# A change to a kernel

A Trainium2 kernel in raw Bass. Each change is traced through the code before it is run; then its result is given, and at the end why.

## The inputs

From the reference program:

~~~python
D_MODEL = 1024
BATCH = 1
SEQ = 2048
DEPTH = 1
D_MIX = D_MODEL
D_LRU = D_MIX // 2
D_HY = D_MIX - D_LRU
LRU_HEADS = 8
LRU_HEAD_DIM = D_LRU // LRU_HEADS
LRU_CONV = 4
LRU_C = 8.0
HY_ORDER = 2
HY_CONV = 3
HY_BANDS = 16
HY_EMB = 2 * HY_BANDS + 1
HY_FFN = 64
HY_FAST_DECAY_PCT = 0.3
HY_SLOW_DECAY_PCT = 1.5
HY_DECAY_TARGET = 1e-2
D_IN = 2 * D_LRU + (HY_ORDER + 1) * D_HY
N_GROUPS = 4
EXPERTS_PER_GROUP = 8
N_EXPERTS = N_GROUPS * EXPERTS_PER_GROUP
TOP_K = 2
D_EXPERT = D_MODEL // 2
MOE_BLOCK = 128
EPS = 1e-6
kernel_name = "hybrid_lru_hyena_hmoe_encoder"
~~~

The reference program's inputs, by name, type and shape:

~~~text
x: float32 [1, 2048, 1024]
norm_mix_g: float32 [1, 1024]
w_in: float32 [1, 1024, 2560]
lru_conv_w: float32 [1, 4, 512]
lru_conv_b: float32 [1, 512]
lru_wr_f: float32 [1, 8, 64, 64]
lru_br_f: float32 [1, 512]
lru_wi_f: float32 [1, 8, 64, 64]
lru_bi_f: float32 [1, 512]
lru_lambda_f: float32 [1, 512]
lru_wr_b: float32 [1, 8, 64, 64]
lru_br_b: float32 [1, 512]
lru_wi_b: float32 [1, 8, 64, 64]
lru_bi_b: float32 [1, 512]
lru_lambda_b: float32 [1, 512]
hy_conv_w: float32 [1, 3, 1536]
hy_conv_b: float32 [1, 1536]
hy_filt_w1: float32 [1, 33, 64]
hy_filt_b1: float32 [1, 64]
hy_filt_freq1: float32 [1, 64]
hy_filt_w2: float32 [1, 64, 64]
hy_filt_b2: float32 [1, 64]
hy_filt_freq2: float32 [1, 64]
hy_filt_w3: float32 [1, 64, 2048]
hy_skip: float32 [1, 2, 512]
grp_norm_lru_g: float32 [1, 512]
grp_norm_hy_g: float32 [1, 512]
w_out: float32 [1, 1024, 1024]
norm_ffn_g: float32 [1, 1024]
router_group_w: float32 [1, 1024, 4]
router_group_b: float32 [1, 4]
router_expert_w: float32 [1, 1024, 32]
router_expert_b: float32 [1, 32]
exp_w1: float32 [1, 32, 1024, 512]
exp_w3: float32 [1, 32, 1024, 512]
exp_w2: float32 [1, 32, 512, 1024]
norm_final_g: float32 [1024]
~~~

## The kernel

This version passes the check below. Parts that the changes do not touch are left out, as marked.

~~~python
import math
from contextlib import ExitStack
import numpy as np
import concourse.bass as bass
from concourse import mybir
from concourse.bass import ds
P = 128
SEQ, D = 2048, 1024
CH = 512
KC = D // P
CT = CH // P
NCHUNK = SEQ // 512
EPS = 1e-6
N = 2 * SEQ
R = 64
N1, N2 = P, N // P
HALF = N1 // 2
PAIRS = N2 // 2
NT = 16
N_GROUPS, PER_GROUP = 4, 8
N_EXP = N_GROUPS * PER_GROUP
D_EXP = 512
N_BLOCKS = SEQ * 2 // P + N_EXP
LEAD = 2
N_SLOTS = (LEAD + N_BLOCKS) * P
IDX_COLS = LEAD + N_BLOCKS + 2
F32, F16, I32 = mybir.dt.float32, mybir.dt.float16, mybir.dt.int32
# ... lines 28 to 31 left out
    def __init__(self, eng, sem, base=0):
        self.eng, self.sem, self.base, self.n = eng, sem, base, 0
# ... lines 34 to 37 left out
BASE = 16
# ... lines 39 to 55 left out
def in_place(nc, ctx, name, shape):
    offset = -(-nc.sbuf_base // 32) * 32
    low = ctx.enter_context(nc.sbuf_tensor(f"{name}_lo", shape, F32R))
    return low, nc.alloc_sbuf_tensor_at(f"{name}_raw", shape, F32, offset=offset)
def norm_and_filters(nc, dram, h_hi, h_lo, X, invn, ident, kst_out, marks):
    GROUPS = 4
# ... lines 62 to 65 left out
    with ExitStack() as ctx:
        sb = lambda name, shape, dt=F32: ctx.enter_context(nc.sbuf_tensor(name, shape, dt))
        sem = PhaseSemaphores(nc, ctx)
        feats_in, vec_in, w2_in, gain_in, ident_in, f_in = (sem(n, 0) for n in ("feats_in", "vec_in", "w2_in", "gain_in", "ident_in", "f_in"))
        x_in, dec_in = [sem(f"x_in{g}", 0) for g in range(GROUPS)], [sem(f"dec_in{s}", 0) for s in range(4)]
# ... lines 71 to 84 left out
        gain = sb("gain", [P, D])
# ... lines 86 to 97 left out
        pair = lambda name: ctx.enter_context(nc.psum_tensor(name, [P, 2, CH], F32))
        pk, pa = [pair("fk0"), pair("fk1")], [pair("fp0"), pair("fp1")]
        flat = [pk[n // 2][:, n % 2, :] for n in range(4)]
        junk = pa[1].rearrange("p a n -> p (a n)")
        per = NT // GROUPS
        FIRST = 6
        order = [*range(1, N2), 0]
# ... lines 105 to 157 left out
        def _(pe):
# ... lines 159 to 177 left out
            def generate(j):
                if j >= 2:
                    pe.wait_ge(k_ready, j - 1)
                for o in range(2):
                    for h in range(2):
                        rows, out = slice(R * h, R * h + R), slice(R * (h ^ o), R * (h ^ o) + R)
# ... lines 184 to 216 left out
        def _(act):
            for g in range(GROUPS):
                act.dma_start(X[:, g * per:(g + 1) * per, :], x_t[:, g * per:(g + 1) * per, :]).then_inc(x_in[g], 16)
            def square(first, last):
                for i in range(first, last):
                    if i % per == 0:
                        act.wait_ge(x_in[i // per], 16)
                    if i:
                        act.wait_ge(squares, i)
                    act.activation(junk, X[:, i, :], ACT.Square, accum_out=ssq[:, i:i + 1]).then_inc(squares, 1)
            def root(n):
# ... lines 228 to 330 left out
Q_CONV_W, Q_CONV_B, Q_BR, Q_BI, Q_LAM = 0, 4, (5, 7), (6, 8), (9, 10)
Q_HW, Q_HB, Q_GA, N_Q = 11, 20, 23, 25
Q_EXP = (25, 26)
def project_and_lru(nc, dram, h_hi, h_lo, invn, ident, ps, kst_out, marks):
    with ExitStack() as ctx:
        sb = lambda name, shape, dt=F32: ctx.enter_context(nc.sbuf_tensor(name, shape, dt))
        sem = PhaseSemaphores(nc, ctx)
# ... lines 338 to 341 left out
        exp_ready, tanh_ready, sqrt_ready, scanned, y_ready, y_out = (
# ... lines 343 to 358 left out
        I, Q = [spread_out.rearrange("p b l g n -> p (b l g n)"), hc[:, 1, :]], tst.rearrange("p t n -> p (t n)")
# ... lines 360 to 378 left out
        after = lambda f, n=3: 4 * f + n + 1
# ... lines 380 to 387 left out
        marks.update(weighed=weighed, xraw=xraw, WG=WG, fs=fs, mm_done=mm_done, evac=evac, tr_evac=tr_evac, xc_ready=xc_ready, sa_out=sa_out,
                     gates_done=after(gate_place[CT - 1] + 3), projected=after(place["g", CT - 1]),
                     last_chunk=lambda n: after(place["g", CT - 1], n))
        block = yield
        @block.sync
        def _(sp):
# ... lines 394 to 401 left out
            def store_y(c):
                sp.wait_ge(y_ready, c + 1)
                sp.dma_start(dram["YT"][:, :, c, :].rearrange("t p n -> p t n"), Q.rearrange("p (t n) -> p t n", n=P)).then_inc(y_out, 16)
            rows = [("lru_conv_w", Q_CONV_W), ("lru_conv_b", Q_CONV_B), ("lru_br_f", 5), ("lru_bi_f", 6),
# ... lines 406 to 449 left out
        def _(pe):
            def project(j):
                f, s = place[TILES[j]], j % 2
                pe.wait_ge(w_low, j + 1)
                for n in range(NCHUNK):
                    at_least(pe, evac, after(f - 1, n))
                    out = pj[n].rearrange("p (t q) -> p t q", q=P)
                    for k in range(KC):
                        cols = slice(k * P, k * P + P)
                        hi, lo = h_hi[:, 4 * n:4 * n + 4, cols], h_lo[:, 4 * n:4 * n + 4, cols]
# ... lines 460 to 475 left out
            def gate_quarters(c):
                pe.wait_ge(xc_ready, c + 1)
                pe.wait_ge(wg_in, 16 * 8 * (c + 1))
                for kind in range(2):
                    for n in range(NCHUNK):
# ... lines 481 to 483 left out
                        for d in range(2):
                            for h in range(2):
                                rows, out = halves[h], halves[h ^ d]
# ... lines 487 to 631 left out
        def _(dve):
# ... lines 633 to 676 left out
            def gate_result(c):
                by_row = lambda a: a.rearrange("p (n q) -> p n q", n=HALF)
                for n in range(NCHUNK):
                    rows = slice(n * HALF // NCHUNK, (n + 1) * HALF // NCHUNK)
# ... lines 681 to 743 left out
def conv(nc, dram, h_at, ps, kst_out, marks):
    with ExitStack() as ctx:
        sb = lambda name, shape, dt=F32: ctx.enter_context(nc.sbuf_tensor(name, shape, dt))
        sem = PhaseSemaphores(nc, ctx)
# ... lines 748 to 758 left out
        at = lambda name, shape, offset, dt=F32: nc.alloc_sbuf_tensor_at(name, shape, dt, offset=offset)
# ... lines 760 to 858 left out
        def _(pe):
# ... lines 860 to 883 left out
            def inverse(n):
# ... lines 885 to 936 left out
        def _(act):
# ... lines 938 to 948 left out
            def high(k):
                if k % 2 == 0:
                    act.wait_ge(wo_in[k // 2], 16)
                act.activation(w_hi[:, k, :], w_raw[:, k, :], ACT.Copy, scale=gAB[:, k // 4, k % 4:k % 4 + 1]).then_inc(w_high, 1)
# ... lines 953 to 962 left out
            for l in range(NT):
# ... lines 964 to 967 left out
                act.activation(spread_out[:, c % 3, l % 2 * 2, :], (pz, *pk)[l % 3][:, 0, :], ACT.Copy).then_inc(a_act, 1)
# ... lines 969 to 982 left out
        def _(dve):
# ... lines 984 to 1000 left out
            def low(k):
                dve.wait_ge(w_high, k + 1)
                dve.scalar_tensor_tensor(out=w_lo[:, k, :], in0=w_raw[:, k, :], scalar=gAB[:, k // 4, k % 4:k % 4 + 1], in1=w_hi[:, k, :].bitcast(F32),
                                         op0=ALU.mult, op1=ALU.subtract).then_inc(w_low, 1)
# ... lines 1005 to 1038 left out
    B, Inv = np.zeros((HALF, 2, N2, 2, N2)), np.zeros((HALF, 2, N2, 2, N2))
# ... lines 1040 to 1072 left out
def output_projection(nc, dram, ident, marks):
    NL = N_GROUPS + N_EXP
    with ExitStack() as ctx:
        sb = lambda name, shape, dt=F32: ctx.enter_context(nc.sbuf_tensor(name, shape, dt))
        sem = PhaseSemaphores(nc, ctx)
        stage_in, gate_in = [sem(f"stage5_in{s}", 0) for s in range(3)], [sem(f"gate5_in{s}", 0) for s in range(2)]
        y_in, x_in = [sem(f"y_in{s}", 0) for s in range(4)], [sem(f"x5_in{s}", 0) for s in range(2)]
# ... lines 1080 to 1089 left out
        LG, tables, next_phase = yield sem
# ... lines 1091 to 1093 left out
        X2 = sb("X2", [P, 4, D])
        rw, both = sb("rw", [P, KC, R]), sb("both", [P, NL])
        rb = sb("rb", [P, NL])
        gain = sb("gain_ffn", [P, D])
# ... lines 1098 to 1104 left out
        junk = sb("junk5", [P, D])
        st = sb("st5", [P, 2, 12])
        bank = lambda name: ctx.enter_context(nc.psum_tensor(name, [P, 512], F32))
# ... lines 1108 to 1115 left out
        def at_least(eng, s, count):
            if count > 0:
                eng.wait_ge(s, count)
        @block.sync
        def _(sp):
# ... lines 1121 to 1130 left out
            def load_x(t):
                at_least(sp, x2_ready, 2 * t - 2)
                for g in range(2):
                    sp.dma_start(xt[HALF * g:HALF * g + HALF, t % 2, :], x_t[t, g]).then_inc(x_in[t % 2], 16)
# ... lines 1135 to 1165 left out
            sp.wait_ge(table_in, 16 * len(tables))
        @block.gpsimd
        def _(pool):
            def order_quarters(t):
                pool.wait_ge(h_ready, t + 1)
                at_least(pool, h_out, 16 * t)
                pool.tensor_copy(h_quarters[:, :, :, :], h[:, t % 2, :].rearrange("p (q a k) -> p q k a", q=4, k=KC)).then_inc(quartered, 1)
# ... lines 1173 to 1185 left out
        def _(pe):
            def collect(t):
                pe.wait_ge(stage_in[t // 2 % 3], 16 * (t // 6) + 16)
                at_least(pe, zb_split, t)
                for g in range(2):
                    rows = slice(g * HALF, g * HALF + HALF)
# ... lines 1192 to 1212 left out
            def logits(n, tiles=slice(0, 2)):
# ... lines 1214 to 1217 left out
                for k in range(KC):
                    rows = slice(k % 2 * R, k % 2 * R + R)
# ... lines 1220 to 1266 left out
        def _(act):
            def first_half(t):
# ... lines 1269 to 1271 left out
                act.activation(sq[:, s, :], yt[:, t % 4, :], ACT.Square).then_inc(sq_ready, 1)
                at_least(act, projB, 2 * t - 2)
                act.activation(y_hi[:, s, 0, :], yt[:, t % 4, :], ACT.Copy).then_inc(ya_round, 1)
            def second_half(t):
# ... lines 1276 to 1280 left out
                act.activation(junk[:, 0:CH], z[:, s, :], ACT.Square, accum_out=st[:, s, 8:9]).then_inc(z_squared, 1)
                act.wait_ge(z_turned, t + 1)
                act.activation(y_hi[:, s, 1, :], pz[:, :], ACT.Copy).then_inc(zb_round, 1)
            def turned(t):
                for b in range(2):
                    act.wait_ge(tr, 2 * t + b + 1)
                    at_least(act, lg_mm, t // 2)
                    act.activation(hT[:, 4 * b:4 * b + 4, t % 2, :], by_k(pt[b]), ACT.Copy).then_inc(hT_ready, 1)
                act.wait_ge(quartered, t + 1)
                act.dma_start(dram["H2"][t * P:t * P + P, :], h_quarters.rearrange("p q k a -> p (q k a)")).then_inc(h_out, 16)
            def copy_logits(n):
                act.wait_ge(lg_mm, n + 1 + n // (NT // 2 - 1))
                at_least(act, folded, n)
                act.activation(lgS[:, :], lgT, ACT.Copy).then_inc(lg_copied, 1)
            first_half(0)
            second_half(0)
            for t in range(NT):
                s, q = t % 2, t % 4
                act.wait_ge(ms_inv, t + 1)
                act.activation(st[:, s, 4:6], st[:, s, 2:4], ACT.Sqrt).then_inc(rms_ready, 1)
# ... lines 1301 to 1308 left out
                act.dma_start(dram["X2"][t], X2[:, q, :]).then_inc(x2_out[q], 16)
                at_least(act, s2_ready, t)
                act.wait_ge(z_squared, min(t + 2, NT))
                act.activation(junk[:, :], X2[:, q, :], ACT.Square, accum_out=st[:, s, 9:10]).then_inc(s2_ready, 1)
                act.wait_ge(ms2_inv, t + 1)
                act.activation(st[:, s, 7:8], st[:, s, 6:7], ACT.Sqrt).then_inc(rs2, 1)
# ... lines 1315 to 1320 left out
        def _(dve):
            def add_bias(n):
                dve.wait_ge(folded, n + 1)
                dve.tensor_tensor(LG[:, 2 * n:2 * n + 2, :], pl, rb[:, :].unsqueeze(1).broadcast_to([P, 2, NL]), ALU.add).then_inc(lg_ready, 1)
# ... lines 1325 to 1331 left out
            def split_a(t):
# ... lines 1333 to 1335 left out
                dve.tensor_tensor(y_lo[:, s, 0, :], yt[:, t % 4, :], y_hi[:, s, 0, :].bitcast(F32), ALU.subtract).then_inc(ya_split, 1)
            def split_b(t):
                s = t % 2
                dve.wait_ge(zb_round, t + 1)
                dve.tensor_tensor(y_lo[:, s, 1, :], pz[:, :], y_hi[:, s, 1, :].bitcast(F32), ALU.subtract).then_inc(zb_split, 1)
# ... lines 1341 to 1343 left out
            for t in range(NT):
# ... lines 1345 to 1349 left out
                dve.tensor_scalar(st[:, s, 0:1], psq[:, 0:1], 1.0 / CH, EPS, ALU.mult, ALU.add).then_inc(ms, 1)
                dve.wait_ge(ms, t + 1)
                dve.reciprocal(st[:, s, 2:4], st[:, s, 0:2]).then_inc(ms_inv, 1)
# ... lines 1353 to 1355 left out
                dve.wait_ge(x_in[s], 32 * (t // 2) + 32)
# ... lines 1357 to 1377 left out
                dve.tensor_scalar(st[:, s, 10:11], st[:, s, 9:10], 1.0 / D, EPS, ALU.mult, ALU.add).then_inc(ms2, 1)
                dve.wait_ge(ms2, t + 1)
                dve.reciprocal(st[:, s, 6:7], st[:, s, 10:11]).then_inc(ms2_inv, 1)
# ... lines 1381 to 1385 left out
                dve.scalar_tensor_tensor(out=h[:, s, :], in0=X2[:, q, :], scalar=st[:, s, 7:8],
                                         in1=gain[:, :], op0=ALU.mult, op1=ALU.mult).then_inc(h_ready, 1)
            add_bias(NT // 2 - 1)
        yield
def route(nc, marks):
    NL = N_GROUPS + N_EXP
    FAR = 99.0
    with ExitStack() as ctx:
        sem = PhaseSemaphores(nc, ctx)
        steps, e_ready, exp_done, M_ready, counted = (sem(n) for n in ("r_steps", "e_ready", "exp_done", "M_ready", "counted"))
        place_ready, idx_mm, hit = sem("place_ready"), sem("idx_mm"), sem("hit")
        row_ready, col_ready, weight_mm = sem("row_ready"), sem("col_ready"), sem("weight_mm")
# ... lines 1398 to 1404 stand in the diff
            cursor[where] = offset + math.prod(shape[1:]) * (2 if dt == F16 else 4)
            return nc.alloc_sbuf_tensor_at(name, shape, dt, offset=offset)
        tri, ones, pos8, thr, tok, line, again, pad, quarter = (tables[n] for n in ("tri", "ones", "pos8", "thr", "tok", "line", "again", "pad", "quarter"))
        hit16, row16, col16 = (put("wy", n, [P, 2, NT, width], F16) for n, width in (("hit16", IDX_COLS), ("row16", P), ("col16", IDX_COLS)))
        row, col = put("wy", "row", [P, 2, NT, P], F32R), put("wy", "col", [P, 2, NT, 2, IDX_COLS], F32R)
        gates, g_hi, g_lo, slots = put("wy", "gates", [P, 2, NT]), put("wy", "g_hi", [P, 2, NT], F32R), put("wy", "g_lo", [P, 2, NT], F32R), put("wy", "slots", [P, 2, NT], I32)
        sb = lambda name, shape, dt=F32: put("xg", name, shape, dt)
        blank, token, pick = sb("blank", [P, IDX_COLS]), sb("token", [P, IDX_COLS], F16), sb("pick", [P, 4, 4, P // 4], F16)
# ... lines 1413 to 1418 left out
        M = [sb(f"M{i}", [P, NT, N_GROUPS, PER_GROUP]) for i in range(2)]
        Ms, tri16, ones16 = sb("Ms", [P, N_EXP, NT], F16), sb("tri16", [P, P], F16), sb("ones16", [P, P], F16)
        base, total = sb("base", [P, N_EXP * NT]), sb("total", [P, N_EXP])
        over = sb("over", [P, N_EXP, NT - 1])
        nb, cum = sb("nb", [P, N_EXP]), sb("cum", [P, N_EXP])
# ... lines 1424 to 1429 stand in the diff
        block = yield
        @block.gpsimd
        def _(pool):
            by_quarter = ident[:, :].rearrange("p (j b) -> p j b", j=4)
# ... lines 1434 to 1462 left out
        def _(act):
            act.activation(tri16[:, :], tri[:, :], ACT.Copy).then_inc(tables_ready, 1)
            act.activation(ones16[:, :], ones[:, :], ACT.Copy).then_inc(tables_ready, 1)
# ... lines 1466 to 1469 left out
            for c in range(2):
                act.wait_ge(hit, BASE + 2 * c + 2)
                act.activation(row[:, c, :, :], row16[:, c, :, :], ACT.Copy).then_inc(row_ready, 1)
        @block.vector
        def _(dve):
# ... lines 1475 to 1487 left out
            dve.tensor_tensor(e4[:, :, :], lg, over_last(m4[:, :], 4), ALU.subtract).then_inc(e_ready, 1)
# ... lines 1489 to 1493 left out
            dve.tensor_tensor(ex[:, :], m2[:, :], m1[:, :], ALU.subtract).then_inc(e_ready, 1)
# ... lines 1495 to 1529 left out
            for c in range(2):
                dve.tensor_tensor(hit16[:, c, :, :], across(line[:, 0:IDX_COLS], IDX_COLS), over_last(place[:, 0, c, :], IDX_COLS), ALU.is_equal).then_inc(hit, 1)
                dve.tensor_tensor(row16[:, c, :, :], across(line[:, :], P), over_last(place[:, 1, c, :], P), ALU.is_equal).then_inc(hit, 1)
                dve.wait_ge(hit, BASE + 2 * c + 2)
                dve.tensor_tensor(col16[:, c, :, :], hit16[:, c, :, :], over_last(tok[:, :], IDX_COLS), ALU.mult).then_inc(place_ready, 1)
            step(dve.tensor_copy(g_hi[:, :, :], gates[:, :, :]))
            step(dve.tensor_tensor(g_lo[:, :, :], gates[:, :, :], g_hi[:, :, :].bitcast(F32), ALU.subtract))
            def weigh(c, parts=(0, 1)):
                for part in parts:
                    g = (g_hi, g_lo)[part]
                    dve.tensor_tensor(col[:, c, :, part, :], hit16[:, c, :, :], over_last(g[:, c, :].bitcast(F32), IDX_COLS), ALU.mult).then_inc(col_ready, 1)
            weigh(0, (0,))
            dve.wait_ge(idx_mm, BASE + 1)
            dve.tensor_scalar(token[:, :], pr[:, 0:IDX_COLS], 1.0, 1.0, ALU.max, ALU.subtract).then_inc(token_ready, 1)
            step(dve.tensor_scalar(blank[:, :], pr[:, 0:IDX_COLS], 0.0, pad[:, 0:1], ALU.is_equal, ALU.mult))
            dve.scalar_tensor_tensor(out=spot[:, :], in0=pr[:, 0:IDX_COLS], scalar=-1.0, in1=blank[:, :], op0=ALU.add, op1=ALU.add).then_inc(idx_set, 1)
            dve.wait_ge(picked, BASE + 1)
# ... lines 1547 to 1552 stand in the diff
                dve.tensor_tensor(weight[:, :], weight[:, :], pw[:, IDX_COLS:2 * IDX_COLS], ALU.add).then_inc(weight_set, 1)
            marks["set_weight"] = set_weight
        yield
def experts(nc, dram, ident, marks):
    with ExitStack() as ctx:
        sb = lambda name, shape, dt=F32: ctx.enter_context(nc.sbuf_tensor(name, shape, dt))
        sem = PhaseSemaphores(nc, ctx)
        FT = D_EXP // P
        SLABS = KC + FT
# ... lines 1562 to 1576 stand in the diff
        marks["wh_at"] = -(-nc.sbuf_base // 32) * 32
        wh = [sb("wh_hi", [P, KC, D], F32R), sb("wh_lo", [P, KC, D], F32R)]
        marks["wy_at"] = nc.sbuf_base
# ... lines 1580 to 1591 stand in the diff
        py = [bank("pyy0"), bank("pyy1")]
        marks["banks"] = p1, p3, bank("pidx"), bank("pweights"), bank("pquarter")
        marks["ident"] = ident
        x_turned = xT.rearrange("p (j k b) -> p k j b", j=4, k=KC)
        by_part = lambda w, j: w[:, j:j + 2, :].rearrange("p t (c f) -> p c t f", c=2)
        by_j = lambda x: x.rearrange("p k (j b) -> p k j b", j=4)
        def per_block(eng, name, body, following=None, on=lambda e, r: None):
            B = eng.alloc_register(f"block_{name}")
            eng.reg_mov(B, 0)
            def blocks_of(e, r):
                n = eng.value_load(nblk[0:1, 0, ds(e, 1)], min_val=1, max_val=NT)
                with eng.Fori(0, n):
                    body(e, eng.snap(B))
                    on(e, r)
                    eng.reg_add(B, B, 1)
            with eng.Fori(0, N_EXP // 2 - (1 if following else 0)) as e2:
                for r in range(2):
                    blocks_of(e2 * 2 + r, r)
                    if following:
                        following(e2 * 2 + r + 1, eng.snap(B), 1 - r)
            if following:
                blocks_of(N_EXP - 2, 0)
                following(N_EXP - 1, eng.snap(B), 1)
                blocks_of(N_EXP - 1, 1)
            return eng.snap(B)
        def clear_results(dve):
            dve.memset(py[0][:, :], 0.0)
            dve.memset(py[1][:, :], 0.0).then_inc(y_done, 1)
        marks["clear_results"] = clear_results
        block = yield
        @block.sync
        def _(sp):
            with sp.Fori(0, N_EXP) as e:
                for pair in range(PAIRS):
                    if pair < D_PAIRS:
                        sp.wait_ge(lowered, BASE + (e - 1) * D_PAIRS + pair + 1)
                    else:
                        sp.wait_ge(lowered_last, BASE + e)
                    j = 2 * pair
                    if pair < H_PAIRS:
                        for c, name in enumerate(("exp_w1", "exp_w3")):
                            src = dram[name].rearrange("o e (p k) f -> p (o e) k f", p=P)[:, ds(e, 1), j:j + 2]
                            sp.dma_start(slabs[:, pair, c], src.rearrange("p a k f -> p (a k) f")).then_inc(raw_in[pair], 16)
                    else:
                        for k in (j - KC, j - KC + 1):
                            src = dram["exp_w2"].rearrange("o e (k p) f -> p (o e) k f", p=P)[:, ds(e, 1), k]
                            sp.dma_start(raw[:, KC + k, :], src.rearrange("p a f -> p (a f)")).then_inc(raw_in[pair], 16)
        @block.gpsimd
        def _(pool):
            def gather_first():
                for j in range(4):
                    pool.indirect_dma_start(out=xg[:, j, :], out_offset=None, in_=quarter_rows,
                                            in_offset=bass.IndirectOffsetOnAxis(ap=idx[:, j, LEAD:LEAD + 1], axis=0)).then_inc(xg_in, 16)
            def gather(B):
                pool.tensor_copy(cur[:, :], idx[:, :, ds(B + LEAD, 1)].rearrange("p j a -> p (j a)")).then_inc(idx_ready, 1)
                pool.wait_ge(idx_ready, BASE + B)
                pool.sem_inc(pool_passed, 1)
                for j in range(4):
                    pool.indirect_dma_start(out=xg[:, j, :], out_offset=None, in_=quarter_rows,
                                            in_offset=bass.IndirectOffsetOnAxis(ap=cur[:, j:j + 1], axis=0)).then_inc(xg_in, 16)
            def gather_after(B):
                pool.wait_ge(trx, BASE + B + 1)
                pool.wait_ge(xg_in, B * 64 + 64)
                gather(B + 1)
            def scatter(B):
                pool.wait_ge(y_evac, BASE + B + 1)
                pool.tensor_copy(cur_spot[:, :], spot[:, ds(B, 1)]).then_inc(spot_ready, 1)
                pool.wait_ge(spot_ready, BASE + B + 1)
                pool.sem_inc(pool_passed, 1)
                pool.indirect_dma_start(out=rows, out_offset=bass.IndirectOffsetOnAxis(ap=cur_spot[:, :], axis=0),
                                        in_=yb[:, :], in_offset=None, compute_op=ALU.add).then_inc(y_out, 16)
            def split_last(e, B, r):
                pool.wait_ge(rounded, BASE + e * PAIRS + PAIRS)
                hi, lo = (v[:, r * FT + 2:r * FT + 4, :] for v in wy)
                pool.tensor_tensor(lo, raw[:, SLABS - 2:SLABS, :], hi.bitcast(F32), ALU.subtract).then_inc(lowered_last, 1)
            def added(B):
                pool.wait_ge(y_out, B * 16 + 16)
                pool.sem_inc(y_added, 1)
            rows = dram["X2"].rearrange("t p d -> (t p) d")
            quarter_rows = dram["H2"].rearrange("t (q d) -> (t q) d", q=4)
            pool.wait_ge(marks["idx_set"], BASE + 2)
            gather_first()
            gather_after(0)
            split_last(0, 0, 0)
            def body(e, B):
                scatter(B)
# ... lines 1678 to 1689 stand in the diff
            pe.reg_mov(e1, 0)
            pe.reg_mov(place1, 0)
            def products(acc, hi, lo, k, whi, wlo, n):
                for i, (x, w) in enumerate(((hi, whi), (hi, wlo), (lo, whi))):
                    mm = pe.matmul(acc[:, :], x[:, k, :], w, start=(k == 0 and i == 0), stop=(k == n - 1 and i == 2))
# ... lines 1695 to 1699 left out
            def y(B):
                e, place = pe.snap(e1), pe.snap(place1)
                pe.wait_ge(alo_ready, BASE + B + 1)
                pe.wait_ge(y_evac, BASE + B + 1)
                for k in range(FT):
                    if k == 0:
                        pe.wait_ge(lowered, BASE + e * D_PAIRS + D_PAIRS)
                    elif k == 2:
                        pe.wait_ge(lowered_last, BASE + e + 1)
# ... lines 1709 to 1714 left out
            def body(e, B):
                pe.wait_ge(a_ready, BASE + B + 1)
                for k in range(KC):
                    if k % 4 == 0:
                        pe.wait_ge(xlo_ready, BASE + B * 2 + k // 4 + 1)
                    if k % 2 == 0:
                        pe.wait_ge(lowered, BASE + e * D_PAIRS + k // 2 + 1)
                    for acc, cols in ((p1, slice(0, D_EXP)), (p3, slice(D_EXP, 2 * D_EXP))):
                        mm = products(acc, x_hi, x_lo, k, wh[0][:, k, cols], wh[1][:, k, cols], KC)
                    mm.then_inc(used, 1)
# ... lines 1725 to 1732 left out
        def _(act):
            def split_x(B):
                act.wait_ge(trx, BASE + B + 1)
                for h in range(2):
                    some = slice(4 * h, 4 * h + 4)
                    act.activation(by_j(x_hi[:, some, :]), x_turned[:, some], ACT.Copy).then_inc(xhi_ready, 1)
# ... lines 1739 to 1749 stand in the diff
                    j = 2 * pair
                    act.wait_ge(raw_in[pair], BASE + (e + 1) * 32)
                    if pair < H_PAIRS:
                        act.wait_ge(used, BASE + B * KC + j + 2 - KC)
                        act.activation(by_part(wh[0], j), slabs[:, pair], ACT.Copy).then_inc(rounded, 1)
                    else:
                        act.wait_ge(y_done, BASE + B + 1)
                        act.activation(wy[0][:, r * FT + j - KC:r * FT + j - KC + 2, :], raw[:, j:j + 2, :], ACT.Copy).then_inc(rounded, 1)
            split_w(0, 0, 0, range(H_PAIRS))
# ... lines 1759 to 1765 stand in the diff
            def body(e, B):
                split_a(B)
                store_y(B)
                act.wait_ge(used, BASE + B * KC + KC)
                act.wait_ge(a_ready, BASE + B + 1)
                act.activation(s1[:, :], p1[:, :], ACT.Silu).then_inc(s_ready, 1)
# ... lines 1772 to 1780 stand in the diff
                for h in range(2):
                    some = slice(4 * h, 4 * h + 4)
                    dve.wait_ge(xhi_ready, BASE + B * 2 + h + 1)
                    dve.tensor_tensor(by_j(x_lo[:, some, :]), x_turned[:, some], by_j(x_hi[:, some, :]).bitcast(F32), ALU.subtract).then_inc(xlo_ready, 1)
            def turn(B):
                dve.wait_ge(xg_in, B * 64 + 64)
                dve.wait_ge(xhi_ready, BASE + B * 2)
                dve.wait_ge(xlo_ready, BASE + B * 2)
                dve.transpose(xT[:, :], xg.rearrange("p j d -> p (j d)")).then_inc(trx, 1)
                dve.wait_ge(trx, BASE + B + 1)
            def split_a(B):
                dve.wait_ge(ahi_ready, BASE + B + 1)
                dve.tensor_tensor(a_lo[:, :, :], pta.rearrange("p (k n) -> p k n", k=FT), a_hi[:, :, :].bitcast(F32), ALU.subtract).then_inc(alo_ready, 1)
            def split_w(e, B, r, some=range(D_PAIRS)):
                for pair in some:
                    j = 2 * pair
                    dve.wait_ge(rounded, BASE + e * PAIRS + pair + 1)
                    if pair < H_PAIRS:
                        dve.tensor_tensor(by_part(wh[1], j), slabs[:, pair], by_part(wh[0], j).bitcast(F32), ALU.subtract).then_inc(lowered, 1)
                    else:
                        hi, lo = (v[:, r * FT + j - KC:r * FT + j - KC + 2, :] for v in wy)
                        dve.tensor_tensor(lo, raw[:, j:j + 2, :], hi.bitcast(F32), ALU.subtract).then_inc(lowered, 1)
            dve.memset(a[:, :], 0.0).then_inc(a_ready, 1)
            split_w(0, 0, 0, range(2))
            turn(0)
            split_x(0)
            split_w(0, 0, 0, range(2, H_PAIRS))
            marks["set_weight"]()
            split_w(0, 0, 0, range(H_PAIRS, D_PAIRS))
            def body(e, B):
# ... lines 1811 to 1815 left out
                split_x(B + 1)
            split_a(per_block(dve, "dve", body, split_w))
        yield
def final_norm(nc, dram, marks):
    with ExitStack() as ctx:
# ... lines 1821 to 1836 stand in the diff
                    sp.dma_start(gain[:, :], dram["norm_final_g"].partition_broadcast(P)).then_inc(gain_in, 16)
            for t in range(NT):
                sp.wait_ge(o_ready, t + 1)
                for g in range(2):
                    sp.dma_start(out_t[t, g], x[HALF * g:HALF * g + HALF, t, :]).then_inc(o_out, 16)
            sp.wait_ge(o_out, 32 * NT)
# ... lines 1843 to 1858 stand in the diff
                dve.wait_ge(squared, t + 1)
                dve.tensor_scalar(st[:, t, 1:2], st[:, t, 0:1], 1.0 / D, EPS, ALU.mult, ALU.add).then_inc(mean, 1)
# ... lines 1861 to 1874 stand in the diff
    return dict(tri=np.triu(np.ones((P, P), np.float32), 1), ones=np.ones((P, P), np.float32),
                pos8=np.broadcast_to(np.arange(8, dtype=np.float32) - 99, (P, 8)).copy(),
                thr=np.broadcast_to(P * np.arange(1, NT, dtype=np.float32), (P, NT - 1)).copy(),
                tok=(tau[None] * P + p[:, None] + 1).astype(np.float32), pad=(SEQ + 1 + p[:, None]).astype(np.float32), quarter=(p[:, None] // 32).astype(np.float32), line=np.broadcast_to(np.arange(P, dtype=np.float32), (P, P)).copy(),
                again=np.broadcast_to(np.tile((tau > 0).astype(np.float32), N_EXP), (P, N_EXP * NT)).copy())
def build(nc, dram):
    for name, shape, dt in (("L", [2, P, NT, CH], F32), ("YT", [NT, P, CT, P], F32), ("KA", [2, P, N2, CH], F32), ("SA", [2, P, N2, CH], F32), ("SI", [2, P, N2, CH], F32),
                            ("H2", [SEQ, D], F32), ("X2", [NT + 1, P, D], F32)):
        dram[name] = nc.dram_tensor(f"scratch_{name}", shape, dt, kind="Internal").ap()
    with ExitStack() as ctx:
        sb = lambda stack, name, shape, dt=F32: stack.enter_context(nc.sbuf_tensor(name, shape, dt))
# ... lines 1886 to 1889 left out
        marks = {"pool_dma": [carried(n, 0) for n in ("pt_swapped", "xc_exchanged", "exchanged")]}
        with ExitStack() as phase:
# ... lines 1892 to 1903 left out
            filters.send((project_sem, convolve_sem))
# ... lines 1905 to 1911 left out
            convolve.send(output_sem)
            with nc.Block() as block:
                project.send(block)
                convolve.send(block)
            next(convolve, None)
            next(project, None)
        weight, spot = sb(ctx, "weight", [P, IDX_COLS]), sb(ctx, "spot", [P, IDX_COLS], I32)
        nblk = sb(ctx, "nblk", [P, 2, N_EXP], I32)
        xt_at = -(-nc.sbuf_base // 32) * 32
        LG = sb(ctx, "LG", [P, NT, N_GROUPS + N_EXP])
# ... lines 1922 to 1936 stand in the diff
            expert.send(block)
            final.send(block)
        for p in (final, expert, routing):
            next(p, None)
_INS = ["x", "norm_mix_g", "w_in", "lru_conv_w", "lru_conv_b", "lru_wr_f", "lru_br_f", "lru_wi_f", "lru_bi_f", "lru_lambda_f",
# ... lines 1942 to 1945 left out
def kernel(**inputs):
# ... lines 1947 to 1951 left out
    arrays, dram = {}, {}
    tables = {**transform_tables(), **routing_tables()}
# ... lines 1954 to 1956 left out
        dram[name] = nc.dram_tensor(f"in_{name}_dram", a.shape, _mybir.dt.from_np(a.dtype), kind="ExternalInput").ap()
# ... lines 1958 to 1961 left out
~~~

## The check

Each version is built for the chip and then run in the instruction-level simulator with its race detector on. The run must end, and the outputs must be finite and agree with the reference within bounds. A version can fail by a data race, a semaphore race, a deadlock, NaN or inf, wrong values, a read of memory that it has not written, or a refusal by the build. The simulator fills memory that was never written with NaN and refuses most reads of bytes that still belong to an earlier tile.

## Change 1, to the kernel above

~~~diff
--- before.py
+++ after.py
@@ -1398,7 +1398,7 @@
         idx_set, weight_set = sem("idx_set"), sem("weight_set")
         token_ready, picked, tables_ready, pick_ready = sem("token_ready"), sem("picked"), sem("tables_ready"), sem("pick_ready")
         marks.update(idx_set=idx_set, weight_mm=weight_mm, weight_set=weight_set)
-        LG, weight, idx, spot, nblk, tables = yield sem
+        LG, weight, idx, spot, nblk, tables, late_row, late_out = yield sem
         cursor = dict(wy=marks["wy_at"], xg=marks["xg_at"])
         def put(where, name, shape, dt=F32):
             offset = -(-cursor[where] // 32) * 32
@@ -1424,6 +1424,7 @@
         pos = sb("pos", [P, NT, N_EXP])
         sl = sb("sl", [P, 2, NT])
         ex, one1 = sb("ex", [P, NT]), sb("one1", [P, NT])
+        late_tile = put("wy", "late_tile", [P, IDX_COLS], I32)
         assert cursor["wy"] <= marks["wy_end"] and cursor["xg"] <= marks["xg_end"]
         pp, pt, pr, pw, pq = marks["banks"]
         ident = marks["ident"]
@@ -1547,6 +1548,11 @@
             dve.tensor_scalar(idx.rearrange("p j n -> p (j n)"), pq[:, 0:4 * IDX_COLS], quarter[:, 0:1], None, ALU.add).then_inc(idx_set, 1)
             weigh(0, (1,))
             weigh(1)
+            dve.wait_ge(idx_set, BASE + 2)
+            step(dve.tensor_scalar(late_row[:, :], spot[:, :], SEQ - 1, None, ALU.min))
+            step(dve.tensor_scalar(late_out[:, :], late_row[:, :], HALF - 1, 5, ALU.bitwise_and, ALU.logical_shift_left))
+            step(dve.tensor_scalar(late_tile[:, :], late_row[:, :], 6, None, ALU.arith_shift_right))
+            dve.tensor_tensor(late_out[:, :], late_out[:, :], late_tile[:, :], ALU.add).then_inc(weight_set, 1)
             def set_weight():
                 dve.wait_ge(weight_mm, BASE + 1)
                 step(dve.tensor_copy(weight[:, :], pw[:, 0:IDX_COLS]))
@@ -1562,15 +1568,17 @@
         PAIRS, H_PAIRS = SLABS // 2, KC // 2
         raw_in = [sem(f"raw_in{r}") for r in range(PAIRS)]
         pool_passed, act_passed = sem("pool_passed"), sem("act_passed")
-        xg_in, y_out, all_added = sem("xg_in", 0), sem("ye_out", 0), sem("all_added", 0)
-        marks["all_added"] = all_added
+        xg_in, y_out, mostly_added = sem("xg_in", 0), sem("ye_out", 0), sem("mostly_added", 0)
+        marks["mostly_added"] = mostly_added
         rounded, lowered, lowered_last, used = sem("w_rnd"), sem("w_low"), sem("w_low_last"), sem("w_used")
         D_PAIRS = PAIRS - 1
         spot_ready, y_added = sem("spot_ready"), sem("y_added")
+        late_ready, late_in, late_stored = sem("late_ready"), [sem(f"late_in{i}", 0) for i in range(2)], sem("late_stored", 0)
+        marks["late_in"] = late_in
         idx_ready, trx, xhi_ready, xlo_ready = sem("idx_ready"), sem("trx"), sem("xhi_ready"), sem("xlo_ready")
         s_ready, a_ready, tra, ahi_ready, alo_ready, y_done, y_evac = (
             sem(n) for n in ("s_ready", "a_ready", "tra", "ahi_ready", "alo_ready", "y_done", "y_evac"))
-        nblk, idx, spot, weight, xT = yield sem
+        nblk, idx, spot, weight, xT, late_row, late_out = yield sem
         marks["raw_at"] = -(-nc.sbuf_base // 32) * 32
         raw = sb("w_raw", [P, SLABS, D])
         slabs = raw.rearrange("p s d -> p (s d)").rearrange("p (r c t f) -> p r c t f", c=2, t=2, f=D_EXP)
@@ -1580,12 +1588,14 @@
         wy = [sb("wy_hi", [P, 2 * FT, D], F32R), sb("wy_lo", [P, 2 * FT, D], F32R)]
         marks["wy_end"] = nc.sbuf_base
         cur, cur_spot = sb("curidx", [P, 4], I32), sb("curspot", [P, 1], I32)
+        cur_late = sb("curlate", [P, 2, 3], I32)
         marks["xg_at"] = nc.sbuf_base
         xg = sb("xg", [P, 4, D // 4])
+        x_hi_at = -(-nc.sbuf_base // 32) * 32
         x_hi, x_lo = sb("x_hi", [P, KC, P], F32R), sb("x_lo", [P, KC, P], F32R)
         s1, a = sb("s1", [P, D_EXP]), sb("a", [P, D_EXP])
         a_hi, a_lo = sb("a_hi", [P, FT, P], F32R), sb("a_lo", [P, FT, P], F32R)
-        yb = sb("yb", [P, D])
+        yb, yb_last = sb("yb", [P, D]), nc.alloc_sbuf_tensor_at("yb_last", [P, D], F32, offset=x_hi_at)
         marks["xg_end"] = nc.sbuf_base
         bank = lambda name: ctx.enter_context(nc.psum_tensor(name, [P, 512], F32))
         p1, p3, pta = bank("p1"), bank("p3"), bank("pta")
@@ -1678,12 +1688,33 @@
                 gather_after(B + 1)
                 added(B)
             B = per_block(pool, "pool", body, split_last)
-            for last in range(2):
-                scatter(B + last)
-                added(B + last)
-            pool.sem_inc(all_added, 1)
+            pool.wait_ge(used, BASE + B * KC)
+            pool.sem_inc(mostly_added, 1)
             pool.wait_ge(xg_in, B * 64 + 128)
             pool.sem_inc(pool_passed, 1)
+            pool.wait_ge(marks["weight_set"], BASE + 2)
+            for last in range(2):
+                for i, rows_of in enumerate((late_row, late_out, spot)):
+                    pool.tensor_copy(cur_late[:, last, i:i + 1], rows_of[:, ds(B + last, 1)]).then_inc(late_ready, 1)
+            for t in range(NT):
+                pool.wait_ge(marks["x_in"][t], 16)
+            pool.wait_ge(late_ready, BASE + 6)
+            for last, y in enumerate((yb, yb_last)):
+                pool.wait_ge(y_evac, BASE + B + last + 1)
+                pool.sem_inc(pool_passed, 1)
+                pool.indirect_dma_start(out=rows, out_offset=bass.IndirectOffsetOnAxis(ap=cur_late[:, last, 2:3], axis=0),
+                                        in_=y[:, :], in_offset=None, compute_op=ALU.add).then_inc(y_out, 16)
+                pool.wait_ge(y_out, B * 16 + 16 * last + 16)
+                pool.sem_inc(pool_passed, 1)
+            for last in range(2):
+                pool.indirect_dma_start(out=marks["x_late"][:, last, :], out_offset=None, in_=rows,
+                                        in_offset=bass.IndirectOffsetOnAxis(ap=cur_late[:, last, 0:1], axis=0)).then_inc(late_in[last], 16)
+            pool.wait_ge(marks["o_out"], 32 * NT)
+            for last in range(2):
+                pool.wait_ge(marks["late_normed"], last + 1)
+                pool.indirect_dma_start(out=dram["out"].rearrange("o t d -> (o t) d"), out_offset=bass.IndirectOffsetOnAxis(ap=cur_late[:, last, 1:2], axis=0),
+                                        in_=marks["x_late"][:, last, :], in_offset=None).then_inc(late_stored, 16)
+            pool.wait_ge(late_stored, 32)
         @block.tensor
         def _(pe):
             e1, place1 = pe.alloc_register("expert1"), pe.alloc_register("place1")
@@ -1739,11 +1770,14 @@
             def split_a(B):
                 act.wait_ge(tra, BASE + B + 1)
                 act.activation(a_hi[:, :, :], pta.rearrange("p (k n) -> p k n", k=FT), ACT.Copy).then_inc(ahi_ready, 1)
-            def store_y(B):
+            def store_y(B, out=yb):
                 act.wait_ge(y_done, BASE + B + 1)
-                act.wait_ge(y_added, BASE + B)
+                if out is yb:
+                    act.wait_ge(y_added, BASE + B)
+                else:
+                    act.wait_ge(xlo_ready, BASE + B * 2)
                 for c in range(2):
-                    copy = act.activation(yb[:, c * 512:(c + 1) * 512], py[c][:, :], ACT.Copy, scale=weight[:, ds(B, 1)])
+                    copy = act.activation(out[:, c * 512:(c + 1) * 512], py[c][:, :], ACT.Copy, scale=weight[:, ds(B, 1)])
                 copy.then_inc(y_evac, 1)
             def split_w(e, B, r, some=range(PAIRS)):
                 for pair in some:
@@ -1759,7 +1793,7 @@
             split_x(0)
             act.wait_ge(marks["weight_mm"], BASE + 1)
             split_w(0, 0, 0, range(H_PAIRS, PAIRS))
-            act.wait_ge(marks["weight_set"], BASE + 1)
+            act.wait_ge(marks["weight_set"], BASE + 2)
             act.wait_ge(a_ready, BASE + 1)
             act.activation(s1[:, 0:1], a[:, 0:1], ACT.Silu).then_inc(act_passed, 1)
             act.wait_ge(act_passed, BASE + 1)
@@ -1772,9 +1806,8 @@
                 split_x(B + 1)
             B = per_block(act, "act", body, split_w)
             split_a(B)
-            for last in range(2):
-                store_y(B + last)
-            act.sem_inc(act_passed, 1)
+            store_y(B)
+            marks["store_last"] = lambda: store_y(B + 1, yb_last)
         @block.vector
         def _(dve):
             def split_x(B):
@@ -1821,16 +1854,20 @@
         sem = PhaseSemaphores(nc, ctx)
         gain_in, o_out = sem("gain8_in", 0), sem("o_out", 0)
         x_in = [sem(f"x8_in{t}", 0) for t in range(NT)]
-        squared, mean, inverse, root, o_ready = (sem(n, 0) for n in ("f_squared", "f_mean", "f_inverse", "f_root", "f_out"))
+        squared, mean, inverse, root, o_ready, late_normed = (sem(n, 0) for n in ("f_squared", "f_mean", "f_inverse", "f_root", "f_out", "late_normed"))
+        marks.update(x_in=x_in, o_out=o_out, late_normed=late_normed)
         yield sem
         at = lambda name, shape, offset: nc.alloc_sbuf_tensor_at(name, shape, F32, offset=offset)
         x, junk = at("xfin", [P, NT, D], marks["wh_at"]), at("junk8", [P, 2, D], marks["raw_at"])
-        gain, st = at("gain_fin", [P, D], marks["raw_at"] + 8 * D), at("st8", [P, NT, 4], marks["raw_at"] + 12 * D)
+        gain, st = at("gain_fin", [P, D], marks["raw_at"] + 8 * D), at("st8", [P, NT + 2, 4], marks["raw_at"] + 12 * D)
+        marks["x_late"] = x_late = at("x_late", [P, 2, D], marks["raw_at"] + 16 * D)
+        tile = lambda t: x[:, t, :] if t < NT else x_late[:, t - NT, :]
         out_t = dram["out"].rearrange("o (n l g) d -> l g n (o d)", g=2, l=NT)
+        STORE = 5
         block = yield
         @block.sync
         def _(sp):
-            sp.wait_ge(marks["all_added"], 1)
+            sp.wait_ge(marks["mostly_added"], 1)
             for t in range(NT):
                 sp.dma_start(x[:, t, :], dram["X2"][t]).then_inc(x_in[t], 16)
                 if t == 0:
@@ -1843,16 +1880,20 @@
         @block.scalar
         def _(act):
             def square(t):
-                act.wait_ge(x_in[t], 16)
+                act.wait_ge(x_in[t] if t < NT else marks["late_in"][t - NT], 16)
                 if t >= 2:
                     act.wait_ge(squared, t - 1)
-                act.activation(junk[:, t % 2, :], x[:, t, :], ACT.Square, accum_out=st[:, t, 0:1]).then_inc(squared, 1)
+                act.activation(junk[:, t % 2, :], tile(t), ACT.Square, accum_out=st[:, t, 0:1]).then_inc(squared, 1)
             square(0)
-            for t in range(NT):
-                if t + 1 < NT:
+            for t in range(NT + 2):
+                if t == STORE:
+                    marks["store_last"]()
+                if t + 1 < NT + 2 and t + 1 != NT:
                     square(t + 1)
                 act.wait_ge(inverse, t + 1)
                 act.activation(st[:, t, 3:4], st[:, t, 2:3], ACT.Sqrt).then_inc(root, 1)
+                if t + 1 == NT:
+                    square(NT)
         @block.vector
         def _(dve):
             def invert(t):
@@ -1861,14 +1902,16 @@
                 dve.wait_ge(mean, t + 1)
                 dve.reciprocal(st[:, t, 2:3], st[:, t, 1:2]).then_inc(inverse, 1)
             invert(0)
-            for t in range(NT):
-                if t + 1 < NT:
+            for t in range(NT + 2):
+                if t + 1 < NT + 2 and t + 1 != NT:
                     invert(t + 1)
                 dve.wait_ge(root, t + 1)
                 if t == 0:
                     dve.wait_ge(gain_in, 16)
-                dve.scalar_tensor_tensor(out=x[:, t, :], in0=x[:, t, :], scalar=st[:, t, 3:4], in1=gain[:, :],
-                                         op0=ALU.mult, op1=ALU.mult).then_inc(o_ready, 1)
+                dve.scalar_tensor_tensor(out=tile(t), in0=tile(t), scalar=st[:, t, 3:4], in1=gain[:, :],
+                                         op0=ALU.mult, op1=ALU.mult).then_inc(o_ready if t < NT else late_normed, 1)
+                if t + 1 == NT:
+                    invert(NT)
         yield
 def routing_tables():
     tau, p = np.arange(NT), np.arange(P)
@@ -1922,15 +1965,16 @@
         tables = {name: sb(ctx, f"{name}_table", list(dram[name].shape)) for name in ("tri", "ones", "pos8", "thr", "tok", "quarter", "line", "again", "pad")}
         xT = nc.alloc_sbuf_tensor_at("xT", [P, D], F32, offset=xt_at)
         idx = nc.alloc_sbuf_tensor_at("idx", [P, 4, IDX_COLS], I32, offset=xt_at + 4 * D)
-        assert xt_at + 4 * D + 16 * IDX_COLS <= nc.sbuf_base - 32
+        late_row, late_out = (nc.alloc_sbuf_tensor_at(n, [P, IDX_COLS], I32, offset=xt_at + 4 * D + -(-16 * IDX_COLS // 32) * 32 + i * -(-4 * IDX_COLS // 32) * 32) for i, n in enumerate(("late_row", "late_out")))
+        assert xt_at + 4 * D + 24 * IDX_COLS + 96 <= nc.sbuf_base
         routing, expert, final = route(nc, marks), experts(nc, dram, ident, marks), final_norm(nc, dram, marks)
         last_sems = [next(p) for p in (routing, expert, final)]
         output.send((LG, tables, last_sems))
         with nc.Block() as block:
             output.send(block)
         next(output, None)
-        expert.send((nblk, idx, spot, weight, xT))
-        routing.send((LG, weight, idx, spot, nblk, tables))
+        expert.send((nblk, idx, spot, weight, xT, late_row, late_out))
+        routing.send((LG, weight, idx, spot, nblk, tables, late_row, late_out))
         next(final)
         with nc.Block() as block:
             routing.send(block)
~~~

### Trace

1. Hunks in order.
- `route` yield: new names `late_row`, `late_out`.
- `late_tile` [P, IDX_COLS] I32 is put in the `wy` region.
- Four DVE instructions on `spot`, `late_row`, `late_out`, `late_tile`; a second increment of `weight_set`.
- Semaphores: `all_added` becomes `mostly_added`; new `late_ready`, `late_in`, `late_stored`.
- `cur_late` [P,2,3]; `yb_last` [P,D] aliased at `x_hi_at`.
- Pool tail: two `scatter`/`added` removed; early `mostly_added`, late scatters, gathers into `x_late`, scatters into `out`.
- `store_y` takes `out`; for `yb_last` it waits on `xlo_ready`.
- ACT waits `weight_set` BASE+2; last store moves to `final_norm`; one `act_passed` increment goes.
- `final_norm`: `st` grows to NT+2, `x_late` at `raw_at + 16*D`, tiles 16 and 17, `STORE = 5`.
- `build`: offsets of `late_row`, `late_out`, new assert.

2. Placement. IDX_COLS = 2+64+2 = 68. `idx` takes 1088 bytes, `late_row` sits at +1088, `late_out` at +1088+288, ending at 1648 < 24·68+96 = 1728. The assert needs 5824 bytes from `xt_at`. `LG` is 2304; tables: 512+512+32+60+64+4+512+2048+4 = 3748; sum 6052. It holds. The new tensors alias the tables from offset 5184 up: unpadded, `again` spans 4000 to 6048 and `pad` follows at 6048, beyond 5744. `again` is used in left-out lines on DVE ahead of `place`; `idx` already overlaps it. `x_late` spans raw bytes 16384 to 24576; `st` spans 12288 to 12576. No overlap.

3. New DVE instructions. `dve.wait_ge(idx_set, BASE + 2)` orders the read of `spot`; each later read is behind `step`. The two-op form pairs `bitwise_and` with a shift, both bit operations. Whether the builder takes integer immediates here is not printed. Indices: row r = t·128 + g·64 + n in X2; `out_t` gives out row n·32 + l·2 + g; r>>6 = 2t+g, (r&63)<<5 = 32n. They match. Pad rows 2048+p clip to 2047, whose duplicates all carry one gathered row, so the repeated scatter writes equal data.

4. `late_tile` in `wy`: does ACT overwrite it early? `split_w(0,0,0, range(H_PAIRS, PAIRS))` follows `weight_mm` and writes `wy[0][:, 0:4]`, bytes 0 to 16 KiB. The cursor: hit16 4352, row16 8192, col16 4352, row 16384, col 17408, four of 128: 51200. `late_tile` lies at 51200 to 51472, that is `wy_lo` offset 18432, slab 4, the r=1 half. DVE writes slabs 4, 5 in `split_w` for expert 1, much later on the same engine, behind `rounded`, which ACT raises after its wait on `weight_set` BASE+2. Closed.

5. `weight_set`. The new increment comes first (17), `set_weight` second (18), both on DVE in order. Both printed waiters use BASE+2. Sound.

6. What does `mostly_added` guarantee? Call the total block count T. Pool runs `added(T-1)` last, so `y_out` ≥ 16T and all earlier adds have landed. SP then loads `x` onto `wh` (64 KiB, 16 tiles of 4096) and `gain` onto `raw` +8192. `pool.wait_ge(used, BASE + B * KC)` covers PE reads of `wh`: `used` gains KC per block, T·KC at the end. DVE writes of `wh[1]` precede those through `lowered`, and DVE reads of `slabs` pairs 0 to 3 likewise. `raw` pairs 4, 5 lie at 32 KiB up, untouched. `junk`, `st` and `x_late` lie in the first 24 KiB. Closed by the `used` wait.

7. Late scatter-add against SP's reads of X2: `pool.wait_ge(marks["x_in"][t], 16)` for all 16 tiles precedes it. The gathers follow `y_out` ≥ 16T+32. With last=0 the wait is 16T+16, met only by the DMA just issued, since the next is issued after it. Ordered.

8. `store_y(T)` into `yb` waits `y_added` ≥ BASE+T; Pool has made T increments. Met. It raises `y_evac`; `scatter(B)` waits BASE+B+1 for `store_y(B)`, so the k-th store gives BASE+B+1, and the late waits BASE+T+1, BASE+T+2 match.

9. `store_y(T+1, yb_last)` waits `xlo_ready` ≥ BASE + (T+1)·2. DVE runs `split_x(0)` and `split_x(B+1)` for B up to T−1: T+1 calls, 2T+2 increments. Reachable exactly. `yb_last` covers `x_hi` (4096 bytes). Last writer: ACT `split_x(T)`, ordered via `xhi_ready` to `xlo_ready`. Last DVE reader: `split_x(T)`. Last PE reader: body T−1. Is that ordered? `y_done` ≥ BASE+T+2 comes from PE's `y`, and ACT's body T−1 already waited `used` ≥ BASE+T·KC. Closed. `y_done` T+2 needs `y(T)`: `y(B)` waits `y_evac` BASE+B+1, i.e. `store_y(B)`, and yields what `store_y(B+1)` awaits; `y(T)` needs `store_y(T)` and DVE `split_a(T)`, both ahead. No cycle.

10. `weight[:, ds(B+1, 1)]` is built in a later `@block.scalar` section from a snapped register value; that register is not rewritten after the loop. The handling of it across sections is not printed.

11. The gather: `gather_after(T)` at body T−1 issues gather T+1; `xg_in` totals 64(T+2), matching `B*64+128`, unchanged. `cur_late` copies: six increments, wait BASE+6. Columns T, T+1 ≤ 65 < 68.

12. Values. With LEAD = 2, `scatter(B)` uses `spot[:, B]`, real block B−2; columns T, T+1 are the last two blocks. Early tiles miss these rows' adds, store stale rows, and the late scatter overwrites them after `o_out` ≥ 512. A token in both late blocks is gathered twice after both adds, with equal results; two scatters in flight then write the same `out` row. Is that ordered? `late_stored` is not waited between them. Both DMAs name the whole `out` tensor through indirect offsets. Rows collide when both blocks hold pads: a partly filled block clips all pads to 2047. The last block almost surely has pads (about 128 tokens per expert, 4096/32); the previous block has pads if it belongs to expert 30, and none if expert 31 spans two blocks.

13. The lines: `pool.wait_ge(marks["late_normed"], last + 1)` then the DMA, twice. The wait before the second concerns DVE only. The Trainium skill, "DMA: Bandwidth & Descriptors", states that DMAs on one queue are not ordered without the first's completion semaphore. So out row 2047 can be written by both with nothing between. Data are equal, but the accesses are unordered writes. Whether the detector resolves indirect rows or treats one queue as ordered is not stated. Duplicates within one DMA add a similar exposure, and that is new: earlier pads had unique rows 2048+p.

14. Final loops. ACT: square 0, then per t square(t+1), sqrt(t); square(16) after sqrt(15), so `late_in` does not block `o_ready`. t=16: square(17), waits `squared` ≥ 16; junk 1 last written by square(15), count 16. DVE mirrors it. `store_last` at t=5 needs no later work. No deadlock. `x_late` gathers into slab bytes are behind `used`.

15. Weighing. Space, counts, indices and loops close. The open item is step 12 to 13: unordered writes of equal data to shared `out` rows, dependent on routing: overlap needs pads in both blocks or a token shared by experts 30 and 31, both likely when the two blocks belong to different experts. The builder's acceptance in step 3 is unprinted. The forecast is a data race on `out`, with a pass the close alternative.

Verdict before the run: it fails with a data race (chance of passing: 46 in 100).

### Result

The version failed with a data race.

~~~text
RaceCondition: Single-core race (core 0)
WRITE(out_0_dram) without proper synchronization with prior op WRITE(out_0_dram) that updates late_stored to 16, but this WRITE only waited on late_stored >= 0 since its last clear or decrement (64 increments before that are not counted). Both are SDMA packets (numbered per (queue, engine) ring, over the whole run, in the order their producers registered them): prior is packet #266 on SWDGE queue 0 (qPoolDynamic) engine 0; current is packet #267 on SWDGE queue 0 (qPoolDynamic) engine 8: different SDMA engines of one queue, and nothing but a waited semaphore orders packets across engines. Remed [cut]
Prior Instruction I-10516 :  PL DMACopy out=[dt.float32@out_0_dram_set:[[1024, 2048], [1, 1024]]] in=[dt.float32@x_late_9694_set:[[2048, 128], [1, 1024]], dt.int32@curlate_set+1:[[6, 128], [1, 1]], R[Pool_last_index_10514]] queue=qPoolDynamic mode=Copy oob_is_err=True cce_op=AluOpType.bypass single_packet=False ant_dge_precooked=False  update:S[late_stored]+=16
Current Instruction I-10520 :  PL DMACopy out=[dt.float32@out_0_dram_set:[[1024, 2048], [1, 1024]]] in=[dt.float32@x_late_9694_set+1024:[[2048, 128], [1, 1024]], dt.int32@curlate_set+4:[[6, 128], [1, 1]], R[Pool_last_index_10518]] queue=qPoolDynamic mode=Copy oob_is_err=True cce_op=AluOpType.bypass single_packet=False ant_dge_precooked=False  update:S[late_stored]+=16
~~~

## Trying a fix

Steps 12 and 13 found it: I-10516 and I-10520 both write `out_0_dram` from `x_late`, and the second has waited only for `late_stored >= 0`, not the first's 16. Packets #266 and #267 are on engines 0 and 8. The repair must supply that completion wait.

~~~diff
--- before.py
+++ after.py
@@ -1715,5 +1715,5 @@
                 pool.indirect_dma_start(out=dram["out"].rearrange("o t d -> (o t) d"), out_offset=bass.IndirectOffsetOnAxis(ap=cur_late[:, last, 1:2], axis=0),
                                         in_=marks["x_late"][:, last, :], in_offset=None).then_inc(late_stored, 16)
-            pool.wait_ge(late_stored, 32)
+                pool.wait_ge(late_stored, 16 * last + 16)
         @block.tensor
         def _(pe):
~~~

Pool now waits for 16 before the second store and still for 32 at the end. Only the first store can supply the 16, and nothing that produces `late_normed` waits for Pool there, so no cycle arises. Space is unchanged. The late adds already have this wait, and the two gathers write separate halves of `x_late`. What remains is repeated rows inside one store, which carry equal data, or a wrong value that the race hid. A pass is likely. Chance of passing: 86 in 100.

The patched version passed the check.

The pass confirms that the missing wait was the fault and that no second fault shows in this check; the patched version was not run on a chip. The wait for 16 cures the ordering and gives up only the overlap of the two stores into `out`. Rows repeated inside one store keep the clip to `SEQ - 1` and stay as they were, with equal data.

## Why change 1 failed

Only a waited semaphore orders packets of different DMA engines: the message says so, and the Trainium skill, "DMA: Bandwidth & Descriptors", agrees. Before the change, SP alone stored to `out`, each store with its own rows, and `added` separated the scatters into X2. By the code both gathers follow both adds, so a shared row carries equal data and either landing order gives the same output: likely only the checker objects (chip not run).

The trace in hindsight. The forecast was right. Steps 12 and 13 decided it.

Step 15 names the overlaps too narrowly: a pad clipped to 2047 in one block also meets the real token 2047 in the other, so pads in both blocks or a shared token are not needed.

Settled: packets on different engines of one queue do not count as ordered, per the message, and the build accepted the integer immediates of step 3 and the snapped register of step 10. Still open: whether the detector resolves indirect rows, and which row, if any, collided in this run.

The second exposure of step 13, duplicates within one DMA, is untouched: the patched version keeps the `SEQ - 1` clip, and the check did not object.

Step 2 rested on left-out lines for `again`, step 9 on left-out lines for the increments of `y_done`, and step 12 on a guess about routing.

To carry over. When a change issues two indirect scatters into one DRAM tensor, check whether their index sets can share a row (clipped pads, repeated tokens, a clipped pad against a real row) and whether the first DMA's full completion count is waited on before the second is issued; a wait on the producer of the source data does not order them.
